# A change to a kernel

A Trainium2 kernel in Tile for eight cores. Each change is traced through the code before it is run; then its result is given, and at the end why.

## The inputs

From the reference program:

~~~python
D_MODEL = 2048
BATCH = 1
SEQ = 512
DEPTH = 1
HEAD_DIM = 128
MIX_W = D_MODEL
RET_HEADS = (MIX_W // 2) // HEAD_DIM
RET_W = RET_HEADS * HEAD_DIM
RET_CHUNK = 128
DSA_HEADS = (MIX_W // 2) // HEAD_DIM
DSA_KV_HEADS = 2
DSA_W = DSA_HEADS * HEAD_DIM
DSA_KV_W = DSA_KV_HEADS * HEAD_DIM
IDX_HEADS = 16
IDX_DIM = 64
TOPK_MAX = 256
Q_BLOCK = 128
D_FF = 4 * D_MODEL
N_MOD = 6
IN_SPLITS = (RET_W, RET_W, RET_W, RET_W,
             DSA_W, DSA_KV_W, DSA_KV_W,
             IDX_HEADS * IDX_DIM, IDX_DIM, IDX_HEADS)
IN_WIDTH = sum(IN_SPLITS)
EPS = 1e-6
kernel_name = "hybrid_retention_dsa_adaln_block"
_drawn_inputs = setup_float32
def setup_float32(seed: int = 0) -> dict:
    key = jax.random.key(0)
    ks = jax.random.split(key, 16)
    nrm = jax.random.normal
    f32 = jnp.float32
    return {
        "x": nrm(ks[0], (BATCH, SEQ, D_MODEL), f32),
        "c": nrm(ks[1], (BATCH, D_MODEL), f32),
        "w_ada": nrm(ks[2], (DEPTH, D_MODEL, N_MOD * D_MODEL), f32) * (0.5 * D_MODEL ** -0.5),
        "b_ada": nrm(ks[3], (DEPTH, N_MOD * D_MODEL), f32) * 0.01,
        "norm1_g": 1.0 + 0.02 * nrm(ks[4], (DEPTH, D_MODEL), f32),
        "norm2_g": 1.0 + 0.02 * nrm(ks[5], (DEPTH, D_MODEL), f32),
        "w_in": nrm(ks[6], (DEPTH, D_MODEL, IN_WIDTH), f32) * (D_MODEL ** -0.5),
        "ret_beta": 1.0 + 0.02 * nrm(ks[7], (DEPTH, RET_W), f32),
        "q_norm_g": 1.0 + 0.02 * nrm(ks[8], (DEPTH, HEAD_DIM), f32),
        "k_norm_g": 1.0 + 0.02 * nrm(ks[9], (DEPTH, HEAD_DIM), f32),
        "idx_k_norm_g": 1.0 + 0.02 * nrm(ks[10], (DEPTH, IDX_DIM), f32),
        "dsa_beta": 1.0 + 0.02 * nrm(ks[11], (DEPTH, DSA_W), f32),
        "w_out": nrm(ks[12], (DEPTH, MIX_W, D_MODEL), f32) * (MIX_W ** -0.5),
        "w_mlp1": nrm(ks[13], (DEPTH, D_MODEL, D_FF), f32) * (D_MODEL ** -0.5),
        "w_mlp2": nrm(ks[14], (DEPTH, D_FF, D_MODEL), f32) * (D_FF ** -0.5),
    }
def setup_float32(seed=0):
    import zlib
    import numpy as np
    out = dict(_drawn_inputs(seed))
    spreads = {}
    factors = {'b_ada': 3.281,
     'norm1_g': 8.0,
     'norm2_g': 21.226,
     'ret_beta': 36.558,
     'q_norm_g': 8.0,
     'k_norm_g': 8.0,
     'idx_k_norm_g': 8.0,
     'dsa_beta': 25.912}
    for name, (base, spread) in spreads.items():
        noise = np.random.default_rng([zlib.crc32(name.encode()), seed]).standard_normal(out[name].shape)
        drawn = base * np.exp(spread * noise) if base else spread * noise
        out[name] = __import__('jax').numpy.asarray(drawn.astype(out[name].dtype))
    for name, factor in factors.items():
        out[name] = (out[name] * factor).astype(out[name].dtype)
    return out
def setup_inputs():
    return {k: jnp.asarray(v).astype(jnp.bfloat16) for k, v in setup_float32(0).items()}
~~~

## The kernel

This version passes the check below. Parts that the changes do not touch are left out, as marked.

~~~python
import numpy as np
import ml_dtypes
from concourse import bass, mybir
BF = mybir.dt.bfloat16
F16 = mybir.dt.float16
F32 = mybir.dt.float32
OP = mybir.AluOpType
AF = mybir.ActivationFunctionType
AX = mybir.AxisListType
ENG = mybir.EngineType
EPS = 1e-6
NEG = -1e30
# ... lines 13 to 20 left out
def _tables():
# ... lines 22 to 56 left out
    for r in range(8):
# ... lines 58 to 63 left out
        pc[r, :, 4] = al * EPS + 1 - al
# ... lines 65 to 74 left out
def kernel(tc, ins, outs):
# ... lines 76 to 85 left out
    with (
        tc.sbuf_pool(name="per", bufs=1) as per,
        tc.sbuf_pool(name="b1", bufs=1) as b1,
        tc.sbuf_pool(name="b2", bufs=1) as b2,
# ... lines 90 to 93 left out
    ):
        def T(shape, dt, name, pool_=per):
            return pool_.tile(shape, dt, name=name)
# ... lines 97 to 100 left out
        def mps(name="mps", dt=F32):
            return psm.tile([128, 512], dt, name=name, tag="m")
        def view(base, off, shape, dt):
            n = int(np.prod(shape[1:])) * (2 if dt == F32 else 1)
            ap = base[:, off : off + n]
            ap = ap if dt == BF else ap.bitcast(dt)
            if len(shape) == 3:
                ap = ap.rearrange("p (a b) -> p a b", a=shape[1])
            return ap
        arena = T([128, 32768], BF, "arena")
        U = [T([128, 4096], BF, f"U{h}") for h in range(2)]
        wout = T([128, 16, 256], BF, "wout")
        x = [arena[:, 2048 * q : 2048 * (q + 1)].rearrange("p (a d) -> p a d", a=4) for q in range(4)]
        xT = arena[:, 8192:16384].rearrange("p (k t) -> p k t", k=16)
        aAG = [arena[:, 16384 * h : 16384 * (h + 1)].rearrange("p (c r f) -> p c r f", c=4, r=8) for h in range(2)]
        slotAG = [arena[:, 16384 + 2048 * h : 18432 + 2048 * h].rearrange("p (r f) -> p r f", r=8) for h in range(2)]
        slot16 = [slotAG[h].bitcast(F16) for h in range(2)]
        yrAG = [arena[:, 24576 + 2048 * h : 26624 + 2048 * h].rearrange("p (r f) -> p r f", r=8) for h in range(2)]
        ydAG = [arena[:, 28672 + 2048 * h : 30720 + 2048 * h].rearrange("p (r f) -> p r f", r=8) for h in range(2)]
        uAG = [U[h][:].rearrange("p (r f) -> p r f", r=8) for h in range(2)]
        outAG = [[U[h][:, 2048 * t : 2048 * (t + 1)].rearrange("p (r f) -> p r f", r=8) for t in range(2)] for h in range(2)]
        sc1AG = T([128, 8, 2], F32, "sc1AG")
        sh1AG = T([128, 8, 2], F32, "sh1AG")
        sh2AG = T([128, 8, 2], F32, "sh2AG")
# ... lines 125 to 127 left out
        wi1t = [b1.tile([128, 3, 4, 128], BF, name=f"wi1_{q}", offset=3072 * q) for q in range(4)]
        wad = [b1.tile([128, 16, 256], BF, name=f"wad{i}", offset=12288 + 8192 * i) for i in range(2)]
        wi2 = [b2.tile([128, 16, 128], BF, name=f"wi2_{i}", offset=4096 * i) for i in range(4)]
        xg = b2.tile([128, 16, 512], BF, name="xg", offset=16384)
        order = tc.manual_schedule(engines={ENG.SP, ENG.PE, ENG.DVE, ENG.Activation, ENG.Pool})
        with order, tc.collective(
            replica_groups=[list(range(8))],
            shared_outs=[arena[:, 16384:], arena[:, 0:16384], U[0][:], U[1][:], sc1AG[:], sh1AG[:], sh2AG[:]]
            + [t[:] for t in a2aO + ssqAG + [a2aQ]],
            sems=32,
        ) as cc:
            nsem = [0]
            def AG(out, in_, pat="R p f -> S p R f"):
                s = cc.sems[nsem[0]]
                nsem[0] += 1
                inc = cc.remote_dma_broadcast_einops(out, in_, remote_sem=s, repeat=pat)
                cc.wait_inc(s, inc, acquire=[out])
# ... lines 145 to 149 left out
            def after(ins_, dep):
                tc.add_manual_dep(ins_.ins, dep.ins.name, mybir.DependencyInfo(mybir.DependencyClass.Sync, mybir.DependencyReason.DATA))
            sp = nc.sync.dma_start
# ... lines 153 to 157 left out
            ta = T([128, 640], F16, "ta")
            tcs = T([128, 1024], F16, "tcs")
# ... lines 160 to 174 left out
            def load_ada(m, tile):
                return sp(out=tile[:], in_=wada[:, :, bass.ds(pid * 256 + m * 2048, 256)])
# ... lines 177 to 199 left out
            sgn, ff, f1, A1, A2, f6 = (pc[:, i : i + 1] for i in range(6))
# ... lines 201 to 213 left out
            id32 = T([128, 128], F32, "id32")
            idE = T([128, 128], F32, "idE")
            idA2 = T([128, 128], F32, "idA2")
            onesA = T([128, 128], F32, "onesA")
# ... lines 218 to 232 left out
            dve.tensor_tensor(cs[:], cc_raw[:], cr[:], op=OP.mult)
# ... lines 234 to 236 left out
            colps = mps("colps", BF)
# ... lines 238 to 242 left out
            dve.tensor_copy(id32[:], idb)
            dve.tensor_scalar(idE[:], id32[:], EPS, None, op0=OP.mult)
            n1c = cols[:, 0:16]
            mods = T([128, 6, 2], F32, "mods")
            def ada(m, wt_):
                ps = mps("adaps")
                for j in range(2):
                    for k in range(16):
                        pe.matmul(ps[:, 2 * j : 2 * j + 2], wt_[:, k, 128 * j : 128 * (j + 1)], chl[:, k, :], start=k == 0, stop=k == 15)
                sb = rot.tile([128, 4], F32, name="adasb", tag="adasb")
                dve.tensor_copy(sb[:], ps[:, 0:4])
                for j in range(2):
                    r_ = dve.scalar_tensor_tensor(mods[:, m, j : j + 1], sb[:, 2 * j : 2 * j + 1], cols[:, 16 + 6 * j + m : 17 + 6 * j + m], sb[:, 2 * j + 1 : 2 * j + 2], op0=OP.add, op1=OP.add)
                return r_
            m1 = ada(1, wad[0])
            AG(sc1AG[:], mods[:, 1, :])
            after(load_x(1), m1)
# ... lines 260 to 265 left out
            sp(out=rowsC[0:8, :], in_=ins["dsa_beta"][0].rearrange("(k p) -> k p", p=128))
            sp(out=rowsC[8:9, :], in_=ins["ret_beta"][0:1, bass.ds(pid * 128, 128)])
            sp(out=rowsC[9:10, :], in_=ins["q_norm_g"][0:1, :])
            sp(out=rowsC[10:11, :], in_=ins["k_norm_g"][0:1, :])
            sp(out=rowsC[11:12, 0:64], in_=ins["idx_k_norm_g"][0:1, :])
            sp(out=rowsC[11:12, 64:128], in_=ins["idx_k_norm_g"][0:1, :])
            sp(out=rowsC[12:14, :], in_=ins["norm2_g"][0, bass.ds(pid * 256, 256)].rearrange("(k p) -> k p", p=128))
            load_wi2(0, 0)
            load_wi2(0, 1)
            sp(out=ta[:], in_=dta[:, :])
            sp(out=t32[:], in_=d32[:, :])
            sp(out=tb[:], in_=dbf[:, 128:672])
            sp(out=cbt[:], in_=dcb[bass.ds(pid, 1), :, :].rearrange("o p f -> p (o f)"))
            gp = T([128, 16], F32, "gp")
            gpf = T([128, 16], F32, "gpf")
            psG, p_iq, p_sl, p_dq = acc("psG"), acc("p_iq"), acc("p_sl"), acc("p_dq")
            def xt(q):
                for kk in range(4):
                    k = 4 * q + kk
                    ps = scp("xtp", BF)
                    for a in range(4):
                        pe.transpose(ps[:, 128 * a : 128 * (a + 1)], x[q][:, a, 128 * kk : 128 * (kk + 1)], idb)
                    if kk % 2 == 0:
# ... lines 289 to 299 stand in the diff
            def prep(q):
                for k in range(4 * q, 4 * q + 4):
                    w = wi1t[q]
                    wh = whp[:, 2 * k : 2 * k + 2, :]
                    act.activation(wh, w[:, 0:2, k % 4, :], AF.Copy, scale=gp[:, k : k + 1])
                    for c in (1, 0):
                        dve.scalar_tensor_tensor(wlo[c][:, k, :], w[:, c, k % 4, :], (gp, gpf)[c][:, k : k + 1], wh[:, c, :], op0=OP.mult, op1=OP.subtract)
            def mm_sl(q):
                for k in range(4 * q, 4 * q + 4):
                    pe.matmul(p_sl[:], wlo[1][:, k, :], xT[:, k, :], start=k == 0, stop=k == 15)
            def mm_hi(q):
                for k in range(4 * q, 4 * q + 4):
                    pe.matmul(p_iq[:], whp[:, 2 * k, :], xT[:, k, :], start=k == 0, stop=False)
            def mm_lo(q):
                for k in range(4 * q, 4 * q + 4):
                    pe.matmul(p_iq[:], wlo[0][:, k, :], xT[:, k, :], start=False, stop=False)
            def mk_wd(q):
                for k in range(4 * q, 4 * q + 4):
                    dve.tensor_scalar(wd[:, k, :], wi1t[k // 4][:, 2, k % 4, :], gp[:, k : k + 1], None, op0=OP.mult)
            def mm_dq(q):
                for k in range(4 * q, 4 * q + 4):
                    pe.matmul(p_dq[:], wd[:, k, :], xT[:, k, :], start=k == 0, stop=False)
            def make_xg(q):
                for k in range(4 * q, 4 * q + 4):
                    dve.tensor_scalar(xg[:, k, :], xT[:, k, :], gp[:, k : k + 1], None, op0=OP.mult)
            dg0 = view(arena, 4096, [128, 4, 128], F32)
            dg = T([128, 4, 128], F32, "dg")
            ms = T([128, 4], F32, "ms")
            rms_b, rms2 = (view(U[0], 1024 * i, [128, 512], F32) for i in range(2))
            xt(0)
            dve.scalar_tensor_tensor(gp[:], sc1AG[:].rearrange("p r j -> p (r j)"), 1.0, n1c, op0=OP.add, op1=OP.mult)
            dve.tensor_scalar(gpf[:], gp[:], ff, None, op0=OP.mult)
            sh1 = T([128, 16, 2], BF, "sh1")
            sh1f = sh1AG[:].rearrange("p r j -> p (r j)")
            bias = T([128, 7], F32, "bias")
            rb16 = T([128, 512], BF, "rb16")
            dgb = T([128, 5, 128], BF, "dgb")
            def biases(lo, blocks):
                n = len(blocks)
                ps = mps("biasps")
                for i, w in enumerate(blocks):
                    for k in range(16):
                        pe.matmul(ps[:, 2 * i : 2 * i + 2], w(k), sh1[:, k, :], start=k == 0, stop=k == 15)
                sb = rot.tile([128, 8], F32, name="biassb", tag="biassb")
                dve.tensor_copy(sb[:, 0 : 2 * n], ps[:, 0 : 2 * n])
                sv = sb[:, 0 : 2 * n].rearrange("p (i two) -> p i two", two=2)
# ... lines 346 to 395 stand in the diff
                    p_qk[i] = acc(f"p_qk{i}")
                    for k in range(16):
                        pe.matmul(p_qk[i][:], wi2[i][:, k, :], xg[:, k, :], start=k == 0, stop=False)
                        yield
            g_qk = gen_qk()
            def fill(g, n):
                for _ in range(n):
                    if next(g, "end") == "end":
                        return
            slot_in = [view(arena, 256 * h, [128, 256], F16) for h in range(2)]
            a2aI = [view(U[0], 2048 + 768 * h, [128, 8, 48], F32) for h in range(2)]
            a2aQI = view(U[0], 3584, [128, 8, 32], F32)
            def own(ap):
                return ap.rearrange("p (b s j) -> p b s j", b=2, s=8)
            def tmp(name, bufs=2):
                return rot.tile([128, 256], F32, name=name, tag=name, bufs=bufs)
            class H:
                pass
# ... lines 414 to 426 stand in the diff
                act.activation(m2[:], m2[:], AF.Exp, scale=-0.5)
                return m2
            def slot2(h):
                o = P[h]
                m2 = rs_of(pss_[h])
                sv = tmp("sv", 1)
                dve.scalar_tensor_tensor(sv[:], o.vs[:], sgn, m2[:], op0=OP.mult, op1=OP.mult)
                hi = rot.tile([128, 256], F16, name="hi", tag="hi", bufs=1)
                dve.tensor_copy(hi[:], sv[:])
                r_ = dve.scalar_tensor_tensor(slot_in[h], hi[:], f6, sv[:], op0=OP.mult, op1=OP.add)
                AG(slotAG[h], slot_in[h].bitcast(BF))
                return r_
            def add_bias(pp, c, i):
                dve.tensor_scalar(dg[:, i, :], id32[:], bias[:, c : c + 1], None, op0=OP.mult)
                pe.matmul(pp[:], dg[:, i, :], rms_b, start=False, stop=True)
            def add_bias16(pp, c, i):
                dve.tensor_scalar(dgb[:, i, :], idb, bias[:, c : c + 1], None, op0=OP.mult)
                pe.matmul(pp[:], dgb[:, i, :], rb16[:], start=False, stop=True)
            def dq1(h):
                o = P[h]
                sq = tmp("sq")
                act.activation(sq[:], p_dq[:, half(h)], AF.Square)
# ... lines 449 to 460 stand in the diff
                qv = k16[:, :, 32 * h : 32 * h + 32].rearrange("p s (b j) -> p b s j", b=2)
                for b in range(2):
                    ts = slice(256 * h + 128 * b, 256 * h + 128 * (b + 1))
# ... lines 464 to 486 stand in the diff
            dve.tensor_copy(colC[:], colps[:, 0:14])
            dsab = colC[:, 0:8]
            retb, qg, kg, idxg = (colC[:, i : i + 1] for i in (8, 9, 10, 11))
            gqk = T([128, 1], F32, "gqk")
# ... lines 491 to 499 stand in the diff
            def throttled(d, n=2):
                if len(bulk) >= n:
                    after(d, bulk[-n])
                bulk.append(d)
            def load_ada2(m, t_):
                for kh in range(2):
                    throttled(sp(out=t_[:, 8 * kh : 8 * kh + 8, :], in_=wada[:, 8 * kh : 8 * kh + 8, bass.ds(pid * 256 + m * 2048, 256)]))
            for i in range(1, 4):
                for kh in range(2):
# ... lines 509 to 528 stand in the diff
                return w1h[f // 4][:, k, 128 * (f % 4) : 128 * (f % 4 + 1)]
            ik = view(U[1], 0, [128, 512], F32)
            vg = [view(U[1], 1024 + 512 * g, [128, 4, 128], F16) for g in range(2)]
            iqq = [view(U[1], 2048 + 512 * h, [128, 256], F32).rearrange("p (b r j) -> p b r j", b=2, r=8) for h in range(2)]
            qq = [view(U[1], 3072 + 256 * h, [128, 256], F16).rearrange("p (b r j) -> p b r j", b=2, r=8) for h in range(2)]
            orig = [view(arena, 20480 + 512 * h, [128, 256], F32) for h in range(2)]
            wk = [view(arena, 21504 + 512 * h, [128, 256], F32) for h in range(2)]
            L = [view(arena, 22528 + 256 * h, [128, 128], F32) for h in range(2)]
            Z = [view(arena, 23040 + 256 * h, [128, 128], F32) for h in range(2)]
            pool.memset(orig[1][:, 192:256], LOW)
            def ik1(h):
                o = P[h]
                o.psk = mps("psk")
                for i, r in enumerate((4, 5, 6)):
                    pe.matmul(o.psk[:, 0:256], selik, slot16[h][:, r, :], start=i == 0, stop=i == 2)
                o.sq = tmp("sq")
                act.activation(o.sq[:], o.psk[:, 0:256], AF.Square)
            def ik2(h):
                o = P[h]
                ps = mps("ikms")
                pe.matmul(ps[:, 0:256], blk, o.sq[:], start=True, stop=True)
                o.rs = tmp("m2")
                act.activation(o.rs[:], ps[:, 0:256], AF.Ln, bias=epsc[:])
                act.activation(o.rs[:], o.rs[:], AF.Exp, scale=-0.5)
            def ik3(h):
                dve.scalar_tensor_tensor(ik[:, half(h)], P[h].psk[:, 0:256], idxg, P[h].rs[:], op0=OP.mult, op1=OP.mult)
            def hw1(h):
                iv = a2aO[h][:, :, 0:32].rearrange("p r (b j) -> p b r j", b=2)
                act.copy(iqq[h], iv)
                a16 = a2aO[h][:].bitcast(F16)
# ... lines 559 to 562 left out
                P[h].psw = psw
            def qq_copy():
                a16 = a2aQ[:].bitcast(F16)
                for h in range(2):
                    act.copy(qq[h], a16[:, :, 32 * h : 32 * h + 32].rearrange("p r (b j) -> p b r j", b=2))
            def hw2(h):
                dve.tensor_tensor(S32[h][:, :, 0:16], P[h].psw[:, 0:64].rearrange("p (a j) -> p a j", a=4), mask16.unsqueeze(1).to_broadcast([128, 4, 16]), op=OP.mult)
            def scores(b, name):
                h, bb, nk = b // 2, b % 2, 128 * (b + 1)
                r_ = []
                for e in range(2):
                    pr = slice(64 * e, 64 * e + 64)
                    psc = scp("psc")
                    pe.matmul(psc[:, 0:nk], iqq[h][pr, bb].rearrange("p r j -> p (r j)"), ik[pr, 0:nk], start=True, stop=True)
                    r = view(arena, 12288 + 2048 * (b % 2) + 1024 * e, [128, 512], F32)
                    act.activation(r[:, 0:nk], psc[:, 0:nk], AF.Relu)
                    r_.append(r)
                return r_
            def wsum(b, r_, pscore, g0):
# ... lines 582 to 589 left out
            def gen_sort(h):
# ... lines 591 to 605 left out
            ydin = [T([128, 8, 2, 16], BF, f"ydin{h}") for h in range(2)]
# ... lines 607 to 612 left out
            def gen_dsa(b):
# ... lines 614 to 659 left out
            def rotate3(i):
                dve.tensor_tensor(rv16[i], rv16[i], cos, op=OP.mult)
                dve.tensor_tensor(swb[i], swb[i], sin, op=OP.mult)
                dve.tensor_tensor(rot_qk[i], rv16[i], swb[i], op=OP.add)
            rv = view(arena, 4096, [128, 4, 128], F16)
            sg = view(arena, 4608, [128, 4, 128], F32)
            sge = view(arena, 5632, [128, 512], F32)
            rstdc = T([128, 4], F32, "rstdc")
            def bias_vg():
                for i in range(2):
                    dve.tensor_scalar(dgb[:, 3 + i, :], idb, bias[:, 5 + i : 6 + i], None, op0=OP.mult)
            pvg = [None] * 4
            def gen_vg():
                for a in range(4):
                    pvg[a] = acc(f"pvg{a}")
                    for k in range(16):
                        for i in range(2):
                            pe.matmul(pvg[a][:, 128 * i : 128 * (i + 1)], xg[:, k, 128 * a : 128 * (a + 1)], wi2[2 + i][:, k, :], start=(k == 0 and i == 0), stop=False)
                        if k % 2 == 1:
                            yield
                    pe.matmul(pvg[a][:, 0:256], rb16[:, 128 * a : 128 * (a + 1)], dgb[:, 3:5, :].rearrange("p a d -> p (a d)"), start=False, stop=True)
            def vg_out(a):
                act.activation(rv[:, a, :], pvg[a][:, 0:128], AF.Copy, scale=rstdc[:, a : a + 1])
                act.activation(sg[:, a, :], pvg[a][:, 128:256], AF.Copy, scale=rstdc[:, a : a + 1])
            def gate(h):
                lo = 256 * h
                sgf = sg.rearrange("p a d -> p (a d)")[:, lo : lo + 256]
                e_ = sge[:, lo : lo + 256]
                dve.tensor_scalar(e_, sgf, -80.0, None, op0=OP.max)
                act.activation(e_, e_, AF.Exp, scale=-1.0)
                act.activation(e_, e_, AF.Ln, bias=1.0)
                act.activation(e_, e_, AF.Exp, scale=-1.0)
                dve.tensor_tensor(sgf, sgf, e_, op=OP.mult)
            sS = [view(arena, 6656 + (0, 512, 896, 1152)[i], [128, 512 - 128 * i], BF) for i in range(4)]
            def ret_scores(i):
                N = 512 - 128 * i
                ps = scp("psS")
                pe.matmul(ps[:, 0:N], rot_qk[1][:, 128 * i : 128 * (i + 1)], rot_qk[0][:, 128 * i : 512], start=True, stop=True)
                dve.scalar_tensor_tensor(sS[i], ps[:, 0:N], rstdc[:, i : i + 1], D[:, 0:N], op0=OP.mult, op1=OP.mult)
            yrin = [T([128, 256], BF, f"yrin{h}") for h in range(2)]
            def gen_ret(j):
                pso = mps("pso_r")
# ... lines 702 to 707 left out
                lr = rot.tile([128, 1], F32, name="lr", tag="lr")
                act.activation(lr[:], mv[:, 1:2], AF.Ln, bias=mse[:, j : j + 1])
                act.activation(lr[:], lr[:], AF.Exp, scale=-0.5)
                sgr = rot.tile([128, 128], F32, name="sgr", tag="sgr")
                act.activation(sgr[:], sg[:, j, :], AF.Copy, scale=lr[:])
                yield
                y = rot.tile([128, 128], BF, name="y", tag="y")
                dve.scalar_tensor_tensor(y[:], pso[:, 0:128], mv[:, 0:1], sgr[:], op0=OP.subtract, op1=OP.mult)
                pst = scp("pst_r", BF)
                pe.transpose(pst[:, 0:128], y[:], idb)
                act.activation(yrin[j // 2][:, 128 * (j % 2) : 128 * (j % 2 + 1)], pst[:, 0:128], AF.Copy, scale=retb)
                if j % 2 == 1:
                    AG(yrAG[j // 2], yrin[j // 2][:])
# ... lines 721 to 747 stand in the diff
            dve.tensor_reduce(ms[:], dg0, axis=AX.X, op=OP.add)
            dve.tensor_scalar(ms[:], ms[:], 1.0 / 2048, EPS, op0=OP.mult, op1=OP.add)
# ... lines 750 to 829 stand in the diff
            rstd2 = [T([128, 2], F32, f"rstd2{h}") for h in range(2)]
            rms2b = [T([128, 256], F32, f"rms2b{h}") for h in range(2)]
            pm = [None, None]
            def wout_a(h):
                pm[h] = acc("pm")
                for j in range(2):
                    for k in range(8):
                        pe.matmul(pm[h][:, 256 * j : 256 * (j + 1)], wout[:, k, 128 * j : 128 * (j + 1)], yrAG[h][:, k, :], start=(j == 0 and k == 0), stop=False)
            def wout_b(h):
                yd = ydAG[h].rearrange("p c (h b j) -> p h b c j", h=8, b=2)
                for j in range(2):
                    for k in range(8):
                        pe.matmul(pm[h][:, 256 * j : 256 * (j + 1)], wout[:, 8 + k, 128 * j : 128 * (j + 1)], yd[:, k], start=False, stop=(j == 1 and k == 7))
            def resid(h):
                hs = half(h)
                u = rot.tile([128, 2, 256], BF, name="u", tag="vs")
                sq = rot.tile([128, 2, 256], BF, name="sqx", tag="sq")
                for j in range(2):
                    dve.scalar_tensor_tensor(x1[:, j, hs], pm[h][:, 256 * j : 256 * (j + 1)], gate1[:, j : j + 1], xo[:, j, hs], op0=OP.mult, op1=OP.add)
                    act.activation(sq[:, j, :], x1[:, j, hs], AF.Square)
                    dve.tensor_scalar(u[:, j, :], x1[:, j, hs], g2s[:, j : j + 1], None, op0=OP.mult)
                AG(uAG[h], u[:].rearrange("p j t -> p (j t)"))
                ps = mps("ssqp")
                for t in range(2):
                    for j in range(2):
                        pe.matmul(ps[:, t : t + 1], sq[:, j, 128 * t : 128 * (t + 1)], onesb[:], start=j == 0, stop=j == 1)
                si = T([128, 2], F32, f"ssqi{h}")
                dve.tensor_copy(si[:], ps[:, 0:2])
                AG(ssqAG[h][:], si[:])
            def norm_x1(h):
                m = T([128, 2], F32, f"m{h}")
                dve.tensor_reduce(m[:], ssqAG[h][:].rearrange("p r t -> p t r"), axis=AX.X, op=OP.add)
                dve.tensor_scalar(m[:], m[:], 1.0 / 2048, EPS, op0=OP.mult, op1=OP.add)
# ... lines 863 to 866 left out
                ps = mps("rms2p")
                for t in range(2):
                    dve.tensor_scalar(dg[:, 2 * h + t, :], id32[:], ln[:, t : t + 1], None, op0=OP.mult)
                    pe.matmul(ps[:, 128 * t : 128 * (t + 1)], ones32[:], dg[:, 2 * h + t, :], start=True, stop=True)
                act.copy(rms2b[h][:], ps[:, 0:256])
            x1t = T([128, 4, 256], BF, "x1t")
            def x1_tok(h):
                for t in range(2 * h, 2 * h + 2):
                    ps = scp("x1tp", BF)
                    for j in range(2):
                        pe.transpose(ps[:, 128 * j : 128 * (j + 1)], x1[:, j, 128 * t : 128 * (t + 1)], idb)
                    act.copy(x1t[:, t, :], ps[:, 0:256])
            b2c = T([128, 8], F32, "b2c")
            def mlp1(h, f, ain):
# ... lines 881 to 884 left out
                dve.scalar_tensor_tensor(zz[:], rms2b[h][:], b2c[:, f : f + 1], pz[:, 0:256], op0=OP.mult, op1=OP.add)
                dve.scalar_tensor_tensor(ain[:, f % 2, :], zz[:], 0.0, zz[:], op0=OP.max, op1=OP.mult)
            def mlp1_half(h, hook=None):
                for c in range(4):
                    ain = rot.tile([128, 2, 256], BF, name="ain", tag="ain", bufs=3)
                    for i in range(2):
                        mlp1(h, 2 * c + i, ain)
                        if hook:
# ... lines 893 to 904 stand in the diff
                dve.tensor_tensor(ob[:], o1[:], x1t[:, 2 * h + t, :], op=OP.add)
                AG(outAG[h][t], ob[:])
# ... lines 907 to 927 stand in the diff
            for f in range(8):
# ... lines 929 to 969 stand in the diff
~~~

## The check

Each version is built for the chip and then run in the instruction-level simulator with its race detector on. The run must end, and the outputs must be finite and agree with the reference within bounds. A version can fail by a data race, a semaphore race, a deadlock, NaN or inf, wrong values, a read of memory that it has not written, or a refusal by the build. The simulator fills memory that was never written with NaN and refuses most reads of bytes that still belong to an earlier tile. Tile gives a tile its slot at its first write; tiles of one tag take their slots in the order in which the code first writes them, while other ready work may be reordered; a deadlock over slots is found when the kernel is built.

## Change 1, to the kernel above

~~~diff
--- before.py
+++ after.py
@@ -289,11 +289,17 @@
                         dve.tensor_copy(xT[:, k, :], ps[:])
                     else:
                         act.copy(xT[:, k, :], ps[:])
+            ssq = T([128, 4], F32, "ssq")
+            x2d = arena[:, 0:4096].rearrange("p (q a d) -> p a q d", q=2, a=4)
+            def squares(aa):
+                for a in aa:
+                    junk = view(arena, 20480, [128, 1024], BF).rearrange("p (q d) -> p q d", q=2)
+                    act.activation(junk, x2d[:, a], AF.Square, accum_out=ssq[:, a : a + 1])
             def gram(q):
                 for k in range(4 * q, 4 * q + 4):
                     for a in range(4):
                         xa = xT[:, k, 128 * a : 128 * (a + 1)]
-                        pe.matmul(psG[:, 128 * a : 128 * (a + 1)], xa, xa, start=(k == 0 and a == 0), stop=(k == 15 and a == 3))
+                        pe.matmul(psG[:, 128 * a : 128 * (a + 1)], xa, xa, start=(k == 8 and a == 0), stop=(k == 15 and a == 3))
             wlo = [view(U[1], 2048 * c, [128, 16, 128], F16) for c in range(2)]
             wd = b1.tile([128, 16, 128], F16, name="wd", offset=28672)
             whp = view(arena, 28672, [128, 32, 128], F16)
@@ -346,50 +352,43 @@
                 dve.tensor_tensor(bias[:, lo : lo + n], sv[:, :, 0], sv[:, :, 1], op=OP.add)
             def w1col(c):
                 return lambda k: wi1t[k // 4][:, c, k % 4, :]
-            gram(0)
             prep(0)
             xt(1)
             mm_sl(0)
-            gram(1)
-            make_xg(0)
             prep(1)
             mm_hi(0)
-            mm_sl(1)
-            mm_hi(1)
+            squares((0, 1, 2, 3))
+            make_xg(0)
+            make_xg(1)
+            mm_lo(0)
             m0 = ada(0, wad[1])
             AG(sh1AG[:], mods[:, 0, :])
+            mm_sl(1)
             xt(2)
-            mm_lo(0)
+            mm_hi(1)
             gram(2)
-            make_xg(1)
             prep(2)
             act.activation(onesA[:], ones32[:], AF.Copy, scale=A1)
             act.activation(idA2[:], id32[:], AF.Copy, scale=A2)
             xt(3)
             mm_sl(2)
             gram(3)
-            rmsps = mps("rmsps")
-            for h in range(2):
-                sl_ = slice(256 * h, 256 * (h + 1))
-                dve.tensor_tensor(dg0[:, 2 * h : 2 * h + 2, :], psG[:, sl_].rearrange("p (a d) -> p a d", a=2), id32[:].unsqueeze(1).to_broadcast([128, 2, 128]), op=OP.mult)
             dve.tensor_copy(sh1[:, :, 0], sh1f)
             dve.tensor_tensor(sh1[:, :, 1], sh1f, sh1[:, :, 0], op=OP.subtract)
+            rmsps = mps("rmsps")
+            for a in range(4):
+                dve.scalar_tensor_tensor(dg0[:, a, :], psG[:, 128 * a : 128 * (a + 1)], ssq[:, a : a + 1], id32[:], op0=OP.add, op1=OP.mult)
             prep(3)
-            mm_hi(2)
+            mm_lo(1)
+            biases(1, [w1col(1)])
+            dve.tensor_tensor(bias[:, 1:2], bias[:, 1:2], f1, op=OP.mult)
             for h in range(2):
                 sl_ = slice(256 * h, 256 * (h + 1))
                 pe.matmul(rmsps[:, sl_], ones32[:], dg0[:, 2 * h : 2 * h + 2, :].rearrange("p a d -> p (a d)"), start=True, stop=True)
                 act.activation(rms_b[:, sl_], rmsps[:, sl_], AF.Ln, scale=1.0 / 2048, bias=epsc[:])
                 act.activation(rms_b[:, sl_], rms_b[:, sl_], AF.Exp, scale=0.5)
-            biases(1, [w1col(1)])
-            dve.tensor_tensor(bias[:, 1:2], bias[:, 1:2], f1, op=OP.mult)
-            for h in range(2):
-                sl_ = slice(256 * h, 256 * (h + 1))
-                dve.tensor_scalar(rms2[:, sl_], rmsps[:, sl_], 1.0 / 2048, EPS, op0=OP.mult, op1=OP.add)
             mm_sl(3)
             pss_ = [scp("msq_s0"), scp("msq_s1")]
-            for h in range(2):
-                pe.matmul(pss_[h][:, 0:256], idA2[:], rms2[:, 256 * h : 256 * (h + 1)], start=True, stop=False)
             p_qk = [None, None]
             def gen_qk():
                 for i in range(2):
@@ -414,13 +413,16 @@
             P = [H(), H()]
             def half(h):
                 return slice(256 * h, 256 * (h + 1))
-            def slot1(h):
+            def slot1a(h):
                 o = P[h]
                 o.vs = tmp("vs")
                 dve.scalar_tensor_tensor(o.vs[:], rms_b[:, half(h)], bias[:, 1:2], p_sl[:, half(h)], op0=OP.mult, op1=OP.add)
-                sq = tmp("sq")
-                act.activation(sq[:], o.vs[:], AF.Square)
-                pe.matmul(pss_[h][:, 0:256], onesA[:], sq[:], start=False, stop=True)
+                dve.tensor_scalar(rms2[:, half(h)], rmsps[:, half(h)], 1.0 / 2048, EPS, op0=OP.mult, op1=OP.add)
+                o.sq = tmp("sq")
+                act.activation(o.sq[:], o.vs[:], AF.Square)
+            def slot1b(h):
+                pe.matmul(pss_[h][:, 0:256], idA2[:], rms2[:, half(h)], start=True, stop=False)
+                pe.matmul(pss_[h][:, 0:256], onesA[:], P[h].sq[:], start=False, stop=True)
             def rs_of(ps):
                 m2 = tmp("m2")
                 act.activation(m2[:], ps[:, 0:256], AF.Ln)
@@ -449,12 +451,14 @@
                 o.psd = mps("msq_d")
                 pe.matmul(o.psd[:, 0:256], idE[:], rms2[:, half(h)], start=True, stop=False)
                 pe.matmul(o.psd[:, 0:256], onesD[:], sq[:], start=False, stop=True)
+            def slot_copy(h):
+                k16 = a2aI[h].bitcast(F16)
+                act.copy(k16[:, :, 64:96].rearrange("p s (b j) -> p b s j", b=2), own(slot_in[h]))
             def iq_out(h):
                 iv = a2aI[h][:, :, 0:32].rearrange("p s (b j) -> p b s j", b=2)
-                act.copy(iv, own(p_iq[:, half(h)]))
-                k16 = a2aI[h].bitcast(F16)
-                act.copy(k16[:, :, 64:96].rearrange("p s (b j) -> p b s j", b=2), own(slot_in[h]))
+                r_ = act.copy(iv, own(p_iq[:, half(h)]))
                 A2A(a2aO[h][:], a2aI[h])
+                return r_
             def q_out(h):
                 m2 = rs_of(P[h].psd)
                 k16 = a2aQI.bitcast(F16)
@@ -464,23 +468,29 @@
                     r_ = dve.scalar_tensor_tensor(
                         qv[:, b], p_dq[:, ts].rearrange("p (s j) -> p s j", s=8), gqk[:], own(m2[:])[:, b], op0=OP.mult, op1=OP.mult)
                 return r_
-            mm_lo(1)
-            slot1(0)
-            slot1(1)
+            mm_hi(2)
+            slot1a(0)
+            slot1a(1)
             mm_lo(2)
+            slot1b(0)
+            slot1b(1)
             mk_wd(0)
-            last = slot2(0)
             mm_hi(3)
+            slot2(0)
             mm_lo(3)
+            slot2(1)
             biases(0, [w1col(0)])
-            last2 = slot2(1)
             add_bias(p_iq, 0, 1)
-            dve.tensor_copy(rb16[:], rms_b)
+            slot_copy(0)
+            slot_copy(1)
             mk_wd(1)
             iq_out(0)
+            last = iq_out(1)
+            dve.tensor_copy(rb16[:], rms_b)
+            mm_dq(0)
             mk_wd(2)
             mk_wd(3)
-            iq_out(1)
+            mm_dq(1)
             colps = scp("colps2", BF)
             pe.transpose(colps[:, 0:14], rowsC[:], idb[0:14, 0:14])
             colC = T([128, 14], F32, "colC")
@@ -491,9 +501,6 @@
             dve.scalar_tensor_tensor(gqk[:], qg, 128 ** -0.5, kg, op0=OP.mult, op1=OP.mult)
             make_xg(2)
             make_xg(3)
-            mm_dq(0)
-            mm_dq(1)
-            mm_dq(2)
             xo = T([128, 2, 512], BF, "xo")
             sp(out=xo[:], in_=xT[:, bass.ds(pid * 2, 2), :])
             bulk = []
@@ -509,20 +516,23 @@
                     d_ = load_wi2(i, kh)
                     if i == 1 and kh == 0:
                         after(d_, last)
-                    if i == 1 and kh == 1:
-                        after(d_, last2)
                     throttled(d_)
             throttled(sp(out=tcs[:], in_=dcs[:, :]))
             throttled(sp(out=D[:], in_=dpd[bass.ds(pid, 1), :, :].rearrange("o p f -> p (o f)")))
-            wad2 = [arena[:, 8192 + 4096 * i : 12288 + 4096 * i].rearrange("p (k c) -> p k c", k=16) for i in range(2)]
-            load_ada2(2, wad2[0])
+            wad2 = arena[:, 8192:12288].rearrange("p (k c) -> p k c", k=16)
+            wsc2 = b1.tile([128, 16, 256], BF, name="wsc2", offset=16384)
+            wsh2 = b1.tile([128, 16, 256], BF, name="wsh2", offset=24576)
+            load_ada2(2, wad2)
             wo_in = ins["w_out"][0].rearrange("(k p) c -> p k c", p=128)
             for kh in range(2):
                 throttled(sp(out=wout[:, 8 * kh : 8 * kh + 8, :], in_=wo_in[:, 8 * kh : 8 * kh + 8, :]))
             w1in = ins["w_mlp1"][0].rearrange("(k p) c -> p k c", p=128)
             w2in = ins["w_mlp2"][0].rearrange("(k p) c -> p k c", p=128)
-            w1h = [b1.tile([128, 16, 512], BF, name=f"w1_{i}", offset=16384 * i) for i in range(2)]
+            w1h = [None, None]
+            load_ada2(4, wsc2)
+            load_ada2(3, wsh2)
             def load_w1(i):
+                w1h[i] = b1.tile([128, 16, 512], BF, name=f"w1_{i}", offset=16384 * i)
                 for kh in range(4):
                     throttled(sp(out=w1h[i][:, 4 * kh : 4 * kh + 4, :], in_=w1in[:, 4 * kh : 4 * kh + 4, 512 * i : 512 * (i + 1)]))
             def w1(k, f):
@@ -721,27 +731,28 @@
                 yield
             mse = T([128, 4], F32, "mse")
             ik1(0)
-            mm_dq(3)
+            mm_dq(2)
             ik2(0)
-            biases(2, [w1col(2)])
+            ik1(1)
             hw1(0)
-            ik1(1)
             ik3(0)
             hw2(0)
-            add_bias16(p_dq, 2, 0)
+            mm_dq(3)
             psA = acc("pscoreA")
             r1 = scores(1, "a")
             ik2(1)
-            dq1(0)
+            biases(2, [w1col(2)])
             wsum(1, r1, psA, 0)
             act.copy(orig[0][0:64, 0:128], psA[0:64, 0:128])
+            g_sA = gen_sort(0)
+            add_bias16(p_dq, 2, 0)
+            load_w1(0)
+            dq1(0)
             dq1(1)
             hw1(1)
-            g_sA = gen_sort(0)
-            load_w1(0)
             ik3(1)
             hw2(1)
-            fill(g_sA, 4)
+            fill(g_sA, 6)
             q_out(0)
             q_out(1)
             A2A(a2aQ[:], a2aQI)
@@ -750,80 +761,81 @@
             dve.tensor_scalar(mse[:], ms[:], EPS, None, op0=OP.mult)
             act.activation(rstdc[:], ms[:], AF.Ln)
             act.activation(rstdc[:], rstdc[:], AF.Exp, scale=-0.5)
-            fill(g_qk, 12)
-            fill(g_sA, 4)
-            fill(g_qk, 10)
-            fill(g_sA, 3)
             fill(g_qk, 99)
+            fill(g_sA, 5)
             biases(3, [lambda k, i=i: wi2[i][:, k, :] for i in range(2)])
-            r2 = scores(2, "b")
             vtrans(0)
             qq_copy()
+            fill(g_sA, 1)
             rotate1(0)
             rotate1(1)
-            fill(g_sA, 2)
             d0 = gen_dsa(0)
             fill(d0, 1)
             biases(5, [lambda k, i=i: wi2[i][:, k, :] for i in (2, 3)])
-            bias_vg()
             rotate2(0)
             rotate2(1)
+            bias_vg()
             g_vg = gen_vg()
-            fill(g_vg, 9)
+            fill(g_vg, 4)
+            fill(g_sA, 1)
+            fill(d0, 1)
+            fill(g_vg, 4)
+            rotate3(0)
+            fill(g_sA, 1)
+            fill(d0, 1)
+            fill(g_vg, 1)
             vg_out(0)
             fill(g_sA, 1)
-            fill(d0, 1)
-            fill(g_sA, 1)
-            fill(d0, 1)
-            fill(g_vg, 2)
+            rotate3(1)
+            fill(g_vg, 4)
             fill(g_sA, 99)
             d1 = gen_dsa(1)
             fill(d1, 1)
-            rotate3(0)
             vtrans(1)
-            fill(g_vg, 7)
+            ret_scores(0)
+            fill(g_vg, 3)
+            fill(d1, 1)
+            ret_scores(1)
+            fill(g_vg, 2)
             vg_out(1)
-            rotate3(1)
-            fill(d1, 1)
-            gate(0)
-            for i in range(2):
-                ret_scores(i)
             fill(d1, 1)
             AG(ydAG[0], ydin[0][:].rearrange("p h b j -> p (h b j)"))
             rr = [gen_ret(j) for j in range(4)]
+            gate(0)
             fill(rr[0], 1)
             fill(rr[1], 1)
             fill(g_vg, 6)
             fill(rr[0], 1)
             fill(rr[1], 1)
-            ada(2, wad2[0])
+            ada(2, wad2)
+            wg2 = arena[:, 8192:12288].rearrange("p (k c) -> p k c", k=16)
+            load_ada2(5, wg2)
+            r2 = scores(2, "b")
             psB = acc("pscoreB")
+            ada(4, wsc2)
             wsum(2, r2, psB, 0)
             act.copy(orig[1][0:64, 0:192], psB[0:64, 0:192])
             r3 = scores(3, "c")
+            ada(3, wsh2)
+            AG(sh2AG[:], mods[:, 3, :])
+            load_w1(1)
             wsum(3, r3, psB, 2)
             act.copy(orig[1][64:128, :], psB[64:128, 0:256])
-            load_ada2(4, wad2[1])
-            ada(4, wad2[1])
-            g_sB = gen_sort(1)
-            fill(g_sB, 1)
-            fill(g_vg, 9)
-            vg_out(2)
-            fill(g_sB, 1)
-            fill(g_vg, 99)
-            vg_out(3)
-            wsh2 = b2.tile([128, 16, 256], BF, name="wsh2", offset=24576)
-            load_ada2(3, wsh2)
-            load_w1(1)
             gate1 = mods[:, 2, :]
             g2s = T([128, 2], F32, "g2s")
             dve.scalar_tensor_tensor(g2s[:], mods[:, 4, :], 1.0, colC[:, 12:14], op0=OP.add, op1=OP.mult)
+            g_sB = gen_sort(1)
+            fill(g_sB, 2)
+            fill(g_vg, 99)
+            vg_out(2)
+            vg_out(3)
+            for i in range(2, 4):
+                ret_scores(i)
             w2c = [None] * 4
-            for i in range(3):
+            for i in range(4):
                 w2c[i] = b2.tile([128, 16, 256], BF, name=f"w2_{i}", offset=8192 * i)
                 for kh in range(2):
                     throttled(sp(out=w2c[i][:, 8 * kh : 8 * kh + 8, :], in_=w2in[:, 16 * i + 8 * kh : 16 * i + 8 * kh + 8, :]))
-            wg2 = b2.tile([128, 16, 256], BF, name="wg2", offset=24576)
             def w2(k):
                 return w2c[k // 16][:, k % 16, :]
             x1 = T([128, 2, 512], BF, "x1")
@@ -893,12 +905,14 @@
                             hook(2 * c + i)
                     AG(aAG[h][:, c], ain[:].rearrange("p i t -> p (i t)"))
             g2b = T([128, 256], F32, "g2b")
-            def mlp2(h, t):
+            def gen_mlp2(h, t):
                 py = acc("py")
                 for c in range(4):
                     for r in range(8):
                         for i in range(2):
                             pe.matmul(py[:, 0:256], aAG[h][:, c, r, 256 * i + 128 * t : 256 * i + 128 * (t + 1)], w2(8 * r + 2 * c + i), start=(c, r, i) == (0, 0, 0), stop=(c, r, i) == (3, 7, 1))
+                        if r % 4 == 3:
+                            yield
                 o1 = rot.tile([128, 256], F32, name="o1", tag="m2")
                 dve.scalar_tensor_tensor(o1[:], py[:, 0:256], rstd2[h][:, t : t + 1], g2b[:], op0=OP.mult, op1=OP.mult)
                 ob = rot.tile([128, 256], BF, name="ob", tag="ob")
@@ -907,21 +921,14 @@
                 r0 = 256 * h + 128 * t
                 nc.sync.dma_start(out=outs[0][0, r0 : r0 + 128, :].rearrange("p (r f) -> p r f", r=8), in_=outAG[h][t])
             wout_a(0)
+            ada(5, wg2)
             wout_b(0)
             resid(0)
-            for i in range(2, 4):
-                ret_scores(i)
             gate(1)
             fill(rr[2], 1)
             fill(rr[3], 1)
             fill(rr[2], 1)
             fill(rr[3], 1)
-            ada(3, wsh2)
-            AG(sh2AG[:], mods[:, 3, :])
-            load_ada2(5, wg2)
-            x1_tok(0)
-            norm_x1(0)
-            fill(g_sB, 2)
             sh2 = T([128, 16], BF, "sh2")
             dve.tensor_copy(sh2[:], sh2AG[:].rearrange("p r j -> p (r j)"))
             psb2 = mps("psb2")
@@ -929,41 +936,36 @@
                 for k in range(16):
                     pe.matmul(psb2[:, f : f + 1], w1(k, f), sh2[:, k : k + 1], start=k == 0, stop=k == 15)
             dve.tensor_copy(b2c[:], psb2[:, 0:8])
-            d2, d3 = gen_dsa(2), gen_dsa(3)
-            def hook(f):
-                if f == 0:
-                    fill(g_sB, 3)
-                elif f == 1:
-                    fill(g_sB, 4)
-                elif f == 2:
-                    fill(g_sB, 99)
-                    fill(d2, 1)
-                elif f == 3:
-                    fill(d2, 1)
-                    fill(d3, 1)
-                elif f == 4:
-                    fill(d2, 1)
-                    fill(d3, 1)
-                elif f == 5:
-                    fill(d3, 1)
-                    AG(ydAG[1], ydin[1][:].rearrange("p h b j -> p (h b j)"))
-            mlp1_half(0, hook)
-            wout_a(1)
-            wout_b(1)
-            resid(1)
-            ada(5, wg2)
-            w2c[3] = b2.tile([128, 16, 256], BF, name="w2_3", offset=24576)
-            for kh in range(2):
-                throttled(sp(out=w2c[3][:, 8 * kh : 8 * kh + 8, :], in_=w2in[:, 48 + 8 * kh : 56 + 8 * kh, :]))
+            x1_tok(0)
             psg = mps("psg")
             for i in range(2):
                 dve.tensor_scalar(dg[:, i, :], id32[:], mods[:, 5, i : i + 1], None, op0=OP.mult)
                 pe.matmul(psg[:, 128 * i : 128 * (i + 1)], ones32[:], dg[:, i, :], start=True, stop=True)
             act.copy(g2b[:], psg[:, 0:256])
+            fill(g_sB, 1)
+            norm_x1(0)
+            mlp1_half(0, lambda f: fill(g_sB, 2))
+            wout_a(1)
+            g20 = gen_mlp2(0, 0)
+            fill(g_sB, 99)
+            d2, d3 = gen_dsa(2), gen_dsa(3)
+            fill(d2, 1)
+            fill(d3, 1)
+            fill(g20, 2)
+            fill(d2, 1)
+            fill(d3, 1)
+            fill(g20, 2)
+            fill(d2, 1)
+            fill(d3, 1)
+            AG(ydAG[1], ydin[1][:].rearrange("p h b j -> p (h b j)"))
+            fill(g20, 99)
+            wout_b(1)
+            resid(1)
+            g21 = gen_mlp2(0, 1)
+            fill(g21, 5)
             x1_tok(1)
-            mlp2(0, 0)
             norm_x1(1)
+            fill(g21, 99)
             mlp1_half(1)
-            mlp2(0, 1)
-            mlp2(1, 0)
-            mlp2(1, 1)
+            for t in range(2):
+                fill(gen_mlp2(1, t), 99)
~~~

### Trace

1. The hunks in order:
   - `ssq`, `x2d` and `squares` are new, and `gram` starts at k=8. They touch x[0], x[1], arena 20480..21504 and the psG bank.
   - The projection phase is reordered: `gram(0)` and `gram(1)` go, `dg0` adds `ssq`, and rms2 moves.
   - `slot1` is split into `slot1a` and `slot1b`, touching tags vs and sq and the msq banks.
   - `slot_copy` is split out of `iq_out`, and `last` changes.
   - `mm_dq(0)` to `mm_dq(3)` are spread out.
   - `wsc2` and `wsh2` are placed in b1; `w1h` is allocated inside `load_w1`.
   - The index, sort, rotate, `g_vg`, `d0`, `d1` and `ret_scores` order changes. `wg2` goes to arena 8192..12288.
   - `mlp2` becomes a generator; `d2` and `d3` follow `mlp1_half(0)`.

2. Do `squares` and the shortened gram give the same sum? `x2d` views arena 0..4096 as q=2, a=4, d=512, so `x2d[:, a]` is [128,2,512], features 0..1023 of token block a. The gram covers k=8..15, features 1024..2047. `dg0[:, a]` is (psG + ssq) times identity, so its diagonal is the full sum. The later `tensor_reduce(ms[:], dg0, ...)` and the ones32 matmul see the old quantity.

3. Are the psG flags right? The first matmul is k=8, a=0 with `start`. By the Trainium skill's PSUM page it clears the written-bits of the whole bank. Blocks a=1..3 at k=8 then overwrite, and k=9..15 add. The group ends at k=15, a=3.

4. Is the scratch free? `junk` is 20480..21504. slotAG ends at 20480 and whp begins at 28672. `pool.memset(orig[1][:,192:256])` writes 21376..21504, later in the same tracked tile. x[0] and x[1] are read before `slot_in` (0..512) overwrites them. `accum_out` writes a [128,1] fp32 SBUF column, one per a, so all four are written before the DVE reads. The skill describes this output as the sum along the free dim.

5. p_iq runs hi(0), lo(0), hi(1), lo(1), hi(2), lo(2), hi(3), lo(3), and `add_bias` stops it. Only `mm_hi(0)` at k=0 starts. Each `prep(q)` precedes its uses. p_sl runs 0, 1, 2, 3 with start at k=0 and stop at k=15. Neither chain is broken.

6. `rmsps` is first written after the bias tile of `biases(1)`, and its last readers are the two `slot1a` calls. `slot1a(0)` and `slot1a(1)` take two vs and two sq slots; `slot1b` reads `P[h].sq` before any third sq tile, which comes in `ik1`. rms2 is written before the idA2 matmul and before `dq1`. `slot_in[h]` is written in `slot2(h)` before `slot_copy(h)`.

7. Does the new b1 layout hit live data? Byte ranges:
   - wi1t 0..12288, wad0 12288..20480, wad1 20480..28672, wd 28672..32768.
   - wsc2 16384..24576, wsh2 24576..32768, w1_0 0..16384, w1_1 16384..32768.

   wsh2 covers wd, and `load_ada2(3, wsh2)` is written before `mm_dq(2)` and `mm_dq(3)`, which still read wd. This is the sharpest place. Tile's release of wd depends on all its accessors, so the first write to wsh2 must wait for `mm_dq(3)` on PE.

8. Does that wait close a cycle? SP is held at the wsh2 load, and behind it stand `load_w1(0)` and later loads. PE up to `mm_dq(3)` runs ik1(0), mm_dq(2), ik2(0), ik1(1), hw1(0). These need slot AGs, `a2aO`, ta and the tables, all requested before the wsh2 load. `mk_wd(3)` is earlier too. No printed PE instruction up to `mm_dq(3)` needs a later SP load. The AG and A2A code shown names no issuing engine, but those collectives are written earlier.

9. The other b1 overlaps: `biases(2)` reads wi1t before `load_w1(0)`. `ada(4, wsc2)` and `ada(3, wsh2)` precede `load_w1(1)`. `w1` is called only after both entries of `w1h` are set.

10. The arena: wad2 at 8192..12288 is xT k=0..7. `mm_dq(0)`, `mm_dq(1)`, `make_xg` and the `xo` load all precede it. `mm_dq(2)` and `mm_dq(3)` read k=8..15, at 12288..16384. `scores(1)` writes 14336..16384, which is k=12..15, and stands after `mm_dq(3)`. `scores(2)` writes 12288..14336, also later. wg2 overwrites wad2 after `ada(2, wad2)`, and `ada(5, wg2)` precedes `mlp1_half(0)`. Could a peer write aAG[0] there first? `acquire=[out]` names that range.

11. p_dq: start at k=0, then 1, 2, 3, then `biases(2)` before `add_bias16`, then `dq1`. `rb16` is copied earlier. `dq1` reads `rms2`, which is already written.

12. `g_vg` by count: 4+4+1 = 9 closes pvg0, then `vg_out(0)`. Then 4+3+2 more makes 18 in all, which closes pvg1, then `vg_out(1)`. 6 more reaches 24, and the 99 closes pvg2 and pvg3. `rotate3(0)` and `rotate3(1)` precede `ret_scores(0)`; `gate(0)` follows `vg_out(1)`. `ret_scores(2)` and `ret_scores(3)` write sS at 7552..7936, disjoint from live sS blocks. `d0` and `d1` each still get three steps.

13. PSUM slots: in the m tag, psk1 now precedes psw (its pool is not printed), and `ik3(0)` frees psk0 without needing psw. In the tail, pm[1], py and whatever `gen_dsa` holds can be live together. The accumulator pool's depth and the body of `gen_dsa` are left out, so this cannot be added up.

14. The tail: `d2` and `d3` run after `fill(g_sB, 99)`, and while aAG[0] (arena 0..16384) is live. `gen_dsa`'s buffers are left out; the printed L, Z, orig and wk lie above 20480, and vg, ik and qq lie in U[1]. `resid(1)` refills U[1] only after both end. `gen_mlp2` yields 8 times, so 2+2+99 finishes `g20` and 5+99 finishes `g21`. `outAG[0]` overwrites U[0] after `mlp1_half(0)` has read uAG[0]. `g2b`, `b2c` and `norm_x1(0)` are all written before first use.

15. Weighing: no printed line shows a certain fault. The riskiest new access is the wsh2 load over wd, closed by the release that waits for `mm_dq(3)`, with PE independent of the stalled SP queue. The remaining doubt is accumulator slots around `d2`, `d3`, pm and py, which would be a build deadlock. The forecast is a pass.

Verdict before the run: it passes the check (chance of passing: 67 in 100).

### Result

The version failed with a data race.

~~~text
concourse.bass_interp.WorkerRaceCondition: Worker process crashed during simulation: 1 (exit code 1), 2 (exit code 1), 3 (exit code 1), 4 (exit code 1), 5 (exit code 1), 6 (exit code 1), 7 (exit code 1), 8 (exit code 1)
Worker 1 raised bass_rust.RaceCondition: Multi-core race on arena_115: prior op issued by core 0, current op issued by core 2 (detected on core 0)
WRITE(arena_115) without proper synchronization with prior op READ(arena_115) which is core 0 Activation instruction #114, but this WRITE is only synchronized with core 0 Activation instructions through #108.
Prior Instruction I-1562 : ACT Activation wait:S[Activation_88]>=110 out=[dt.float32@sgr_1561_set:[[128, 128], [1, 128]]] in=[dt.float32@arena_115_set+2560:[[16384, 128], [1, 128]], 0, dt.float32@lr_1558_set:[[1, 128], [1, 1]], 0] func=ActivationFunctionType.Copy  update:S[Activation_88]++1 layer=timed_kernel
Current Instruction I-1850 :  PL RemoteDMABroadcastHostgenTriggerAnt wait:S[DVE_88]>=260 out=[dt.bfloat16@arena_115_set+4096:[[32768, 128], [1, 4096]]] in=[dt.bfloat16@ain_1801_set:[[512, 128], [1, 512]]] contiguous_bytes=1024 remote_sem=115 remote_sem_name=collective_14_88 local_sem_update=SyncUpdate(sync_type='semaphore', id=148, ant_name='DMAHOSTGEN3_88', update_mode='sem-add-imm', update_value=16, update_reg=None) src_stride_d=0 src_stride_i=262144 src_stride_j=0 dst_stride_s=1024 dst_stride_i=262144 dst_stride_j=0 dim_i=128 dim_j=1 dst_shared=False cce=0 cce_dtype=0 replica_group_size=8 p [cut]
Prior Instruction Traceback:
File "kernel.py", line 928, in kernel
fill(rr[2], 1)
File "kernel.py", line 402, in fill
if next(g, "end") == "end":
File "kernel.py", line 722, in gen_ret
act.activation(sgr[:], sg[:, j, :], AF.Copy, scale=lr[:])
~~~

## Trying a fix

Core 2 writes core 0's arena 4096..8192, which is `aAG[0][:, 1]`. Core 0's Activation #114 reads float32 offset 2560, bf16 5120, which is `sg[:, 2, :]` in `gen_ret(2)`. Core 2's first sends in `mlp1_half(0)` wait for core 0's `uAG[0]` and `ssqAG[0]`, both sent in `resid(0)`. That covers Activation through #108, likely the last Square there; `gate(1)` and `gen_ret(2)` follow it. `AG(sh2AG[:], ...)` used to come after them and fed `b2c`; the change moved it ahead. Step 10 leaned on `acquire=[out]`, which holds the receiver's own later accesses, not a peer's write. A repair can put the reads of `sg`, `rv` and `sS` before a send that every peer's `mlp1_half(0)` needs. Running `gate(1)` and both `gen_ret` ends before `resid(0)` does so and keeps the early `sh2AG`. The later writes to `aAG[1]`, `uAG[1]` and `outAG` have such a send.

~~~diff
--- before.py
+++ after.py
@@ -924,5 +924,4 @@
             ada(5, wg2)
             wout_b(0)
-            resid(0)
             gate(1)
             fill(rr[2], 1)
@@ -930,4 +929,5 @@
             fill(rr[2], 1)
             fill(rr[3], 1)
+            resid(0)
             sh2 = T([128, 16], BF, "sh2")
             dve.tensor_copy(sh2[:], sh2AG[:].rearrange("p r j -> p (r j)"))
~~~

`y` on DVE reads `pso` and `sgr`, so DVE has waited for those PE and Activation reads before it copies `si`, and the `ssqAG[0]` send carries that order to every peer. `pm[0]` stays live longer, but `gate` and `gen_ret` take only `mps`, `scp` and `rot` tiles, with the same two `pso_r` live. `yrAG[1]` still goes out after `wout_b(0)`. What remains is a second fault hidden by this one, in left-out bodies or in the late `gen_dsa` steps. Chance of passing: 79 in 100.

The patched version passed the check.

The run confirms that the order now suffices for the detector; the patched version was not run on a chip. The patch cures the fault. It puts `resid(0)`'s two sends behind `gate(1)` and the last retention passes. Sending `sh2AG` after those passes should also do (not run). "take only `mps`, `scp` and `rot` tiles" guesses at lines 702 to 707. That later writes are safe also rests on the unseen `gen_dsa`.

## Why change 1 failed

`cc.wait_inc` with `acquire=` executes nothing by default: this core's later accesses of that buffer wait for the count. Before the change the `sh2AG` gather stood after both retention passes, and every `mlp1` needed its result through `b2c`. The `yrAG[1]` gather could not replace it, as only `wout_a(1)` reads it, after `mlp1_half(0)`.

On a chip no wrong data was shown and the send comes several stages later, though no printed line enforces that margin (not run).

The trace in hindsight. Step 10 met the right question and closed it falsely, although it asked it only for wg2: a peer's push needs proof that the receiver has finished with the bytes.

Step 12 placed sS at 7552..7936 but checked it only against other sS blocks, not against `aAG[0][:, 1]`, which also covers sg and sge. Step 1 never listed the move of `AG(sh2AG...)` from after `fill(rr[3], 1)` to before `g_sB`, and step 14 only noted that `b2c` is written before use. Asking which all-core gather lies between `gen_ret`'s reads of `sg` and `mlp1_half(0)` would have shown none that the sender waits for.

Step 15 was wrong that no printed line shows a certain fault and that the wsh2 load over wd was the riskiest access: the lines for `aAG`, `sg` and the moved gather were all printed. The accumulator-slot deadlock doubted there did not occur: the failing version was built and simulated, and the patched version passed.

To carry over. When a gather is moved earlier, list the receivers' reads and writes that its arrival used to prove finished, and check that every peer push into those bytes still depends on something that the receiver sends after them. An `acquire=` on the destination does not give that order.
